# A change to a kernel

A Trainium2 kernel in Tile. Each change is traced through the code before it is run; then its result is given, and at the end why.

## The inputs

From the reference program:

~~~python
D_MODEL = 1024
BATCH = 1
SEQ = 1024
DEPTH = 1
DEC_BATCH = 8
DEC_SEQ = 4
PAST_LEN = 8192
PAGE_SIZE = 128
M_HEADS = 4
M_DK = D_MODEL // 8
M_DV = D_MODEL // 8
M_WIDTH = M_HEADS * M_DV
M_CHUNK = 128
A_HEADS = 8
A_KV_HEADS = 2
A_GROUP = A_HEADS // A_KV_HEADS
A_HEAD_DIM = 64
A_WIDTH = A_HEADS * A_HEAD_DIM
A_KV_WIDTH = A_KV_HEADS * A_HEAD_DIM
WINDOW = 128
ROT_DIM = A_HEAD_DIM // 4
ROPE_THETA = 500000.0
NORM_EPS = 1e-6
IN_SIZES = (M_HEADS * M_DK, M_HEADS * M_DK, M_WIDTH, M_HEADS, M_HEADS, M_WIDTH, M_WIDTH,
            A_WIDTH, A_KV_WIDTH, A_KV_WIDTH, A_WIDTH, D_MODEL, D_MODEL)
IN_COLS = sum(IN_SIZES)
kernel_name = 'hybrid_mlstm_swa_sink_step'
_drawn_inputs = setup_inputs
def setup_inputs(seed: int = 0) -> dict:
    key = jax.random.key(seed)
    ks = jax.random.split(key, 24)
    f32 = jnp.float32
    cw = min(WINDOW, PAST_LEN)
    nrm = lambda k, shape, s: jax.random.normal(k, shape, f32) * s
    b_f = jnp.linspace(3.0, 6.0, M_HEADS, dtype=f32)[None, :] + nrm(ks[17], (DEPTH, M_HEADS), 0.1)
    return {
        'x_prompt': nrm(ks[0], (BATCH, SEQ, D_MODEL), 1.0),
        'x_sample': nrm(ks[1], (DEC_BATCH, DEC_SEQ, D_MODEL), 1.0),
        'state_C': nrm(ks[2], (DEPTH, DEC_BATCH, M_HEADS, M_DK, M_DV), 1.0),
        'state_n': nrm(ks[3], (DEPTH, DEC_BATCH, M_HEADS, M_DK), 1.0),
        'state_m': jax.random.uniform(ks[4], (DEPTH, DEC_BATCH, M_HEADS), f32, 0.0, 2.0),
        'cache_k': nrm(ks[5], (DEPTH, DEC_BATCH, cw, A_KV_HEADS, A_HEAD_DIM), 1.0),
        'cache_v': nrm(ks[6], (DEPTH, DEC_BATCH, cw, A_KV_HEADS, A_HEAD_DIM), 1.0),
        'c_prompt': nrm(ks[7], (BATCH, D_MODEL), 1.0),
        'c_sample': nrm(ks[8], (DEC_BATCH, D_MODEL), 1.0),
        'w_ada': nrm(ks[9], (DEPTH, D_MODEL, 3 * D_MODEL), 0.5 * D_MODEL ** -0.5),
        'b_ada': nrm(ks[10], (DEPTH, 3 * D_MODEL), 0.02),
        'g_norm': 1.0 + nrm(ks[11], (DEPTH, D_MODEL), 0.02),
        'w_in': nrm(ks[12], (DEPTH, D_MODEL, IN_COLS), D_MODEL ** -0.5),
        'b_igate': nrm(ks[13], (DEPTH, M_HEADS), 0.1) - 1.0,
        'b_fgate': b_f,
        'g_mnorm': 1.0 + nrm(ks[14], (DEPTH, M_WIDTH), 0.02),
        'sinks': nrm(ks[15], (DEPTH, A_HEADS), 1.0),
        'w_m_out': nrm(ks[16], (DEPTH, M_WIDTH, D_MODEL), M_WIDTH ** -0.5),
        'w_a_out': nrm(ks[18], (DEPTH, A_WIDTH, D_MODEL), A_WIDTH ** -0.5),
        'w_out': nrm(ks[19], (DEPTH, D_MODEL, D_MODEL), D_MODEL ** -0.5),
        'g_final': 1.0 + nrm(ks[20], (D_MODEL,), 0.02),
    }
def setup_inputs(seed=0):
    import zlib
    import numpy as np
    out = dict(_drawn_inputs(seed))
    spreads = {}
    factors = {}
    for name, (base, spread) in spreads.items():
        noise = np.random.default_rng([zlib.crc32(name.encode()), seed]).standard_normal(out[name].shape)
        drawn = base * np.exp(spread * noise) if base else spread * noise
        out[name] = __import__('jax').numpy.asarray(drawn.astype(out[name].dtype))
    for name, factor in factors.items():
        out[name] = (out[name] * factor).astype(out[name].dtype)
    return out
~~~

## The kernel

This version passes the check below. Parts that the changes do not touch are left out, as marked.

~~~python
from contextlib import ExitStack
import numpy as np
import concourse.bacc as bacc
import concourse.bass as bass
import concourse.tile as tile
from concourse import mybir
from concourse.bass_utils import run_bass_kernel_spmd
F32 = mybir.dt.float32
F32R = mybir.dt.float32r
I32 = mybir.dt.int32
BF16 = mybir.dt.bfloat16
AF = mybir.ActivationFunctionType
# ... lines 13 to 15 left out
DRAM = bass.MemoryType.DRAM
D = 1024
SEQ = 1024
NB = 8
NT = 4
NS = NB * NT
T = SEQ + NS
NH = 4
PAST = 8192
WIN = 128
EPS = 1e-6
NEG = -1e30
KT = D // 128
PIECES = ((0, 384), (384, 384), (768, 288))
# ... lines 30 to 32 left out
def shape_constants():
# ... lines 34 to 66 left out
    sm = np.full((128, 2, WIN + NS), NEG, f)
# ... lines 68 to 72 left out
def job_columns():
    o = np.cumsum([0, 512, 512, 512, 4, 4, 512, 512, 512, 128, 128, 512, 1024])
    mq, mk, mv, mi, mf, mo, mz, aq, ak, av, az, gm, ga = (int(v) for v in o)
# ... lines 76 to 89 left out
class Side:
    def __init__(self, limits):
        self.now = 0.0
        self.streams = {n: {"max": m, "gap": g, "wait": [], "live": [], "next": 0.0} for n, (m, g) in limits.items()}
    def add(self, stream, gen):
        self.streams[stream]["wait"].append(gen)
    def step(self, st, item):
        try:
            item[1] = self.now + next(item[0])
        except StopIteration:
            st["live"].remove(item)
    def tick(self):
        for st in self.streams.values():
            if st["wait"] and len(st["live"]) < st["max"] and self.now >= st["next"]:
                st["live"].append([st["wait"].pop(0), self.now])
                st["next"] = self.now + st["gap"]
            for item in list(st["live"]):
# ... lines 107 to 112 stand in the diff
            while st["wait"] or st["live"]:
                if not st["live"]:
                    st["live"].append([st["wait"].pop(0), self.now])
                item = st["live"][0]
                self.now = max(self.now, item[1])
                self.step(st, item)
def body(tc, a):
    nc = tc.nc
    with ExitStack() as ctx:
        cp = ctx.enter_context(tc.tile_pool(name="cp", bufs=1))
        sp = ctx.enter_context(tc.tile_pool(name="sp", bufs=1))
        ps = ctx.enter_context(tc.tile_pool(name="ps", bufs=1, space=PSUM))
        dp = ctx.enter_context(tc.tile_pool(name="dp", bufs=1, space=DRAM))
        def pg(shape, name):
            return ps.tile(shape, F32, tag="g", bufs=2, name=name)
        def pa(shape, name):
            return ps.tile(shape, F32, tag="a", bufs=2, name=name)
        def pb(shape, name):
            return ps.tile(shape, F32, tag="b", bufs=2, name=name)
# ... lines 132 to 145 stand in the diff
            if last_pe[0] is not None:
                tc.add_manual_dep(i, last_pe[0].name, mybir.DependencyInfo(
                    mybir.DependencyClass.NoSync, mybir.DependencyReason.DATA), reason="order of the products")
            last_pe[0] = i
        def mm(out, lhsT, rhs, start, stop, share=1, more=False):
            n = int(np.prod(rhs.shape[1:]))
            side.now += max(n, 250) / 2400 if rhs.dtype == F32R else max(n * 4 // share, 128) / 2400
            in_order(nc.tensor.matmul(out, lhsT, rhs, start=start, stop=stop, skip_group_check=more))
        def tr(out, in_, idn):
            side.now += 0.11
            in_order(nc.tensor.transpose(out, in_, idn))
        def recip_sqrt(v, shape, name):
            yi = sm(shape, name + "_y", 2)
            w = sm(shape, name + "_w", 2)
# ... lines 160 to 178 left out
        gmn, bada, gnorm = vec[:, 0:4], vec[:, 4:20], vec[:, 20:28]
        def load_x(p):
            kn = 2 if p < 2 else 3
            ts = []
# ... lines 183 to 192 left out
        S.activation(ct, cT, AF.Tanh, scale=0.5)
        V.scalar_tensor_tensor(ct, ct, 1.0, cT, op0=ALU.add, op1=ALU.mult)
# ... lines 195 to 197 left out
        early = sp.tile([128, 16, 512], F32, tag="hl", bufs=1, name="early")
        def ada_load(chunk, name, home=None):
            raws = []
            for kk in range(KT // 2):
                if home is None:
                    raw = zt([128, 2, 512], f"adar_{name}{kk}")
                else:
                    raw = early[:, home + 2 * kk:home + 2 * kk + 2]
# ... lines 206 to 228 left out
        V.tensor_scalar(gmn, gmn, 0.5, None, op0=ALU.mult)
# ... lines 230 to 254 left out
        def x_rs(ps_, sums):
            blocks = [(p, i, min(128, PIECES[p][1] - i * 128)) for p in ps_ for i in range(3)]
# ... lines 257 to 293 left out
        def granule(name, tag, bufs, dt=F32):
            return sp.tile([128, 4, 128], dt, tag=tag, bufs=bufs, name=name)
        def raw_tile(name):
            return granule(name, "wr", 9)
# ... lines 298 to 303 left out
        def split4(raw, name, eng=V):
            hi, lo = granule(f"wh_{name}", "wh", 4, F32R), granule(f"wl_{name}", "wl", 4, F32R)
            S.copy(hi, raw)
            eng.tensor_tensor(lo, raw, hi.bitcast(F32), op=ALU.subtract)
            return hi, lo
# ... lines 309 to 312 left out
        def piece(w, rh, rl, kn, name, p, evac):
            wh, wl = w
# ... lines 315 to 334 left out
        def prefetch(n, eng=V):
            if n is not None and n not in ready:
                if n not in loaded:
                    preload(n)
                ready[n] = split_weights(*loaded.pop(n), eng)
        order = []
        def job_part(n, p, evac, rh=h_hi, rl=h_lo, kn=KT):
            piece(ready[n], rh, rl, kn, f"{n[0]}{n[1]}", p, evac)
        def job(n, evac, rh=h_hi, rl=h_lo, kn=KT):
            prefetch(n)
            i = order.index(n)
            prefetch(order[i + 1] if i + 1 < len(order) else None)
            for p in range(3):
                job_part(n, p, evac, rh, rl, kn)
            del ready[n]
# ... lines 350 to 365 left out
        def gates(zg, bias):
# ... lines 367 to 395 left out
            bp = pb([128, 128], "bp")
# ... lines 397 to 425 left out
            am, bl = row[:, 0:32], row[:, 32:64]
# ... lines 427 to 502 left out
        at = {}
# ... lines 504 to 536 left out
        def kv_turn():
            kT, kTs, vT, vn, kns, vns = (at.pop(n) if n == "vT" else at[n] for n in ("k", "kTs", "vT", "vn", "kns", "vns"))
            for u in range(2):
# ... lines 540 to 542 left out
                S.copy(vn[:, u * 4:u * 4 + 4], tp)
                yield 6.0
            tp = pb([128, 3, 128], "kvtp")
            tr(tp[:, 0], kT[:, SEQ - 128:SEQ], ident)
            tr(tp[:NS, 1], kTs, ident)
            tr(tp[:NS, 2], vT[:, SEQ:T], ident)
# ... lines 549 to 552 left out
            dma(a["k_p"], kl)
            dma(a["v_p"], vn[:, 7])
            dma(a["k_s"][0:124], a["cache_k"][4:128])
# ... lines 556 to 564 stand in the diff
            p = zt([128, 2, 2, 256], "p")
            mx = sm([128, 4], "mx", 3)
            scs = [pa([128, 2, 256], f"sc{g}_{b0}_{kv}") for kv in range(2)]
            for i, lo in enumerate(los):
                c = (b0 + i) * 128
                qc, kc = slice(c, c + 128), slice(c - 128 + lo, c + 128)
                for kv, r in enumerate(half_rows):
                    mm(scs[kv][:, i, lo:], q[r, qc], kT[r, kc], start=True, stop=True, share=2)
            for kv in range(2):
                for i, lo in enumerate(los):
                    V.tensor_tensor_reduce(p[:, kv, i, lo:], scs[kv][:, i, lo:], amask[:, lo:], 1.0, sink[:, kv, g:g + 1],
                                           ALU.add, ALU.max, accum_out=mx[:, 2 * kv + i:2 * kv + i + 1])
            nmx = sm([128, 8], "nmx", 3)
# ... lines 578 to 594 left out
            pT = zt([128, 2, 4, 128], "pT")
            for kv in range(2):
                pt = pb([128, 4, 128], f"pt{g}_{b0}_{kv}")
                for j in range(n0, 4):
                    tr(pt[:, j], p[:, kv, j // 2, j % 2 * 128:j % 2 * 128 + 128], ident)
                if kv:
                    V.tensor_copy(pT[:, kv, n0:], pt[:, n0:])
                else:
                    S.copy(pT[:, kv, n0:], pt[:, n0:])
            yield 4.0
            oT = po([128, 2, 128], f"oT{g}_{b0}")
            for j in range(n0, 4):
                i, hf = divmod(j, 2)
                for kv in range(2):
# ... lines 609 to 618 stand in the diff
                t = rope(q, c0, n, qT)
                if p == 2:
# ... lines 621 to 635 stand in the diff
            smask = ht([128, 2, WIN + NS], "smask")
            sinkr = cp.tile([128, 1], F32, name="sinkr")
            dma(kc, a["cache_k"])
# ... lines 639 to 641 left out
            yield 6.0
            for u in range(2):
                tq = pb([128, 4, 128], f"kctp{u}")
                for j in range(4):
# ... lines 646 to 652 stand in the diff
                    qb = qpad[:, b].rearrange("p k g t -> p (k g t)")
                    r = slice(32 * w, 32 * w + 32)
                    mm(sc[r, u, 0:WIN], qb, kcT[:, b], start=True, stop=True)
                    mm(sc[r, u, WIN:], qb, kTs, start=True, stop=True)
            p = ht([128, 2, WIN + NS], "ps")
            mx = cp.tile([128, 2], F32, name="mxs")
            for u in range(2):
                V.tensor_tensor_reduce(p[:, u], sc[:, u], smask[:, u], 1.0, sinkr, ALU.add, ALU.max,
# ... lines 661 to 673 left out
            pt = pb([128, 4, 128], "pts")
            for u in range(2):
                tr(pt[:, u], p[:, u, 0:WIN], ident)
                tr(pt[:NS, 2 + u], p[:, u, WIN:], ident)
            pT = ht([128, 4, 128], "pTs")
            S.copy(pT[:, 0:2], pt[:, 0:2])
            V.tensor_copy(pT[:NS, 2:4], pt[:NS, 2:4])
            yield 7.0
            o = po([128, NB, 2, 16], "os")
            for b in range(NB):
                u, w = divmod(b, 4)
                ob = o[:, b].rearrange("p k n -> p (k n)")
                mm(ob, vc[:, b], pT[:, u, 32 * w:32 * w + 32], start=True, stop=False)
# ... lines 687 to 698 stand in the diff
        vs = cp.tile([128, NH, NS], F32, name="vs")
        gs = cp.tile([128, NH, NS], F32, name="gs")
        def factors(dot, fl_, ssq, shape, name):
            den = sm(shape, name + "den", 2)
# ... lines 703 to 705 left out
            v = sm(shape, name + "v", 2)
# ... lines 707 to 709 left out
            r = recip_sqrt(v, shape, name + "r")
            V.tensor_tensor(den, den, r, op=ALU.mult)
            return den
        def head_jobs(h):
            q = zt([128, SEQ], f"mq{h}")
            k = zt([128, SEQ], f"mk{h}")
            v = zt([128, SEQ], f"mv{h}")
            def keep(dst, smp, scale, eng):
                def ev(p, acc, c0, n):
                    m = n if p < 2 else 256
                    for o, i in ((dst[:, c0:c0 + m], acc[:, :m]),) + (((smp[:, h], acc[:, 256:288]),) if p == 2 else ()):
                        if eng == "v":
                            V.tensor_copy(o, i)
                        else:
                            S.activation(o, i, AF.Copy, scale=scale)
# ... lines 725 to 750 stand in the diff
            def stage_a(p):
                cs = GROUPS[p]
                m, j0 = len(cs), h * 8 + cs[0]
                c0, w = cs[0] * 128, m * 128
                tk = pb([128, 3, 128], f"tk{h}_{p}")
                for i, c in enumerate(cs):
                    tr(tk[:, i], k[:, c * 128:c * 128 + 128], ident)
                kn = ht([128, 3, 128], "kn")
                S.copy(kn[:, :m], tk[:, :m])
                tv = pb([128, 3, 128], f"tv{h}_{p}")
                for i, c in enumerate(cs):
# ... lines 762 to 766 left out
                for i in range(m):
                    G.tensor_scalar(vw[:, i], vn[:, i], wend[:, j0 + i:j0 + i + 1], None, op0=ALU.mult)
                et = ht([128, 3, 128], "et")
                dma(et[:, :m], st["nmd"][j0:j0 + m].unsqueeze(0).to_broadcast((128, m, 128)))
                G.tensor_tensor(et[:, :m], et[:, :m], cmask.unsqueeze(1).to_broadcast((128, m, 128)), op=ALU.add)
# ... lines 772 to 776 left out
                G.tensor_tensor(qw[:, :m], qw[:, :m], q3, op=ALU.mult)
                w_[p] = kn, vn, vw, et, qw
            def stage_b(p):
# ... lines 780 to 790 stand in the diff
                for i, c in enumerate(cs):
                    Cn = sm([128, 129], "C", 5)
                    if c:
                        V.scalar_tensor_tensor(Cn, chain[-1], dec[:, j0 + i:j0 + i + 1], Un[:, i], op0=ALU.mult, op1=ALU.add)
                    else:
                        V.tensor_copy(Cn, Un[:, i])
                    chain.append(Cn)
                C[0] = chain[-1]
                w_[p] = vn, et, qw, chain
            def stage_c(p):
# ... lines 801 to 810 left out
                ssq = sm([128, 3], "mssq", 2)
                for i in range(m):
                    jk = sm([128, 128], "mjk", 2, BF16)
# ... lines 814 to 818 left out
            def stage_d(p):
                cs = GROUPS[p]
                m = len(cs)
                c0, w = cs[0] * 128, m * 128
                ns = w_.pop(p)
# ... lines 824 to 841 stand in the diff
            an, sxb, fls, wes = st["an"], st["sxb"], st["fls"], st["wes"]
            kn = ht([96, 128], "skn", F32R)
            z2 = ht([NS, 161], "sz2")
            vn, et = z2[:, 0:129], z2[:, 129:161]
            Cs = zt([128, NB, 129], f"Cs{h}")
            dma(Cs[:, :, 0:128], a["state_C"][h])
            dma(Cs[:, :, 128], a["state_n"][:, h])
            tk = pb([128, 2, 128], f"stk{h}")
            tr(tk[:NS, 0], ks[:, h], ident)
            tr(tk[:NS, 1], vs[:, h], ident)
            S.copy(kn[0:32], tk[:NS, 0])
            S.copy(kn[32:64], tk[:NS, 0])
# ... lines 854 to 860 stand in the diff
            V.tensor_tensor(et, et, S_[:NS], op=ALU.mult)
            qd = ht([128, 8, 36], "qd")
            G.memset(qd, 0.0)
            v3 = lambda t: t.rearrange("p (b t) -> p b t", t=NT)
            V.tensor_tensor(qd[:, :, 0:NT], v3(qs[:, h]), v3(sxb[:, h, 1]), op=ALU.mult)
            qf = qd.rearrange("p b r -> p (b r)")
            wm = sm([NS, NB], "wm", 2)
            V.tensor_scalar(wm, cst[:NS, C_BM:C_BM + NB], wes[:, h:h + 1], None, op0=ALU.mult)
            vf = zt([NS, NB, 129], f"vf{h}")
            V.tensor_tensor(vf, vn.unsqueeze(1).to_broadcast((NS, NB, 129)),
                            wm.unsqueeze(2).to_broadcast((NS, NB, 129)), op=ALU.mult)
            vm = zt([96, NB, 129], f"vm{h}", F32R)
            S.copy(vm[0:32], vf)
            V.tensor_tensor(vm[32:64], vf, vm[0:32].bitcast(F32), op=ALU.subtract)
            V.tensor_copy(vm[64:96], vf)
            yield 9.0
            num = po([128, 129], f"sn{h}")
# ... lines 878 to 881 left out
            ns4 = ht([128, 129], "sns4")
            S.copy(ns4, num)
            G.tensor_tensor(Cs, Cs, sxb[:, h, 2, 0:NB].unsqueeze(2).to_broadcast((128, NB, 129)), op=ALU.mult)
# ... lines 885 to 891 stand in the diff
            dma(a["C_s"][h], Cs[:, :, 0:128])
            dma(a["n_s"][:, h], Cs[:, :, 128])
            tot = po([128, 129], f"st{h}")
            mm(tot[:NS], cst[:, C_S32:C_S32 + NS], ns4, start=True, stop=True)
            ns = ht([NS, 129], "sns")
            S.copy(ns, tot[:NS])
            ssq = sm([NS, 1], "sssq", 2)
            jk = sm([128, 128], "mjk", 2, BF16)
            S.activation(jk[:NS], ns[:, 0:128], AF.Square, accum_out=ssq)
            f = factors(ns[:, 128:129], fls[:, h:h + 1], ssq, [NS, 1], "fs")
            V.tensor_scalar(ns[:, 0:128], ns[:, 0:128], f, None, op0=ALU.mult)
# ... lines 903 to 910 stand in the diff
                dma(raw, src[k][:, c])
                S.copy(his[k][:, c], raw)
                V.tensor_tensor(los[k][:, c], raw, his[k][:, c].bitcast(F32), op=ALU.subtract)
        HALF = slice(0, 512), slice(512, SEQ)
        u = [None] * KT
        taD, tmD = ([dp.tile([128, T], F32, name=f"{n}{d}") for d in range(KT)] for n in ("taD", "tmD"))
        def gated(d, src):
            tt = []
            for p, (c0, n) in enumerate(PIECES):
                tt.append(ht([128, 384], f"tg{d}_{p}"))
                dma(tt[p][:, :n], src[d][:, c0:c0 + n])
# ... lines 922 to 924 left out
        def att_out(d, y):
            u[d] = zt([128, T], f"u{d}")
            tt = gated(d, taD)
            def ev(p, acc, c0, n):
                V.scalar_tensor_tensor(u[d][:, c0:c0 + n], tt[p][:, :n], 1.0, acc[:, :n], op0=ALU.add, op1=ALU.mult)
            job(("w_ao", d), ev, *pick(y), 4)
        def mem_out(d, y):
            tt = gated(d, tmD)
            def ev(p, acc, c0, n):
                t, us = tt[p][:, :n], u[d][:, c0:c0 + n]
# ... lines 935 to 990 stand in the diff
                        t = self.raw[c, kh] = raw_tile(f"wr_{n[0]}{n[1]}_{kh}")
                        dma(t, a["w1"][JOBS[n]][:, 4 * kh:4 * kh + 4])
            def samples(self):
                acc = pb([128, 128], "smp")
                for k in range(4):
                    for j in range(4):
                        mm(acc[32 * j:32 * j + 32], c32[:, 4 * (j % 2) + k], self.raw[j // 2, j % 2][:, k],
                           start=(k == 0), stop=(k == 3), share=4)
                self.sums = ht([128, 128], "smps")
                S.copy(self.sums, acc)
# ... lines 1001 to 1093 stand in the diff
                pass
        steps = lambda g, n: [next(g, None) for _ in range(n)]
        def pair(ks, p, accs):
            c0, n = PIECES[p]
            for k in ks:
                for job_, acc in zip(order[:2], accs):
                    wh, wl = ready[job_]
                    o = acc[:, :n]
                    mm(o, wh(k), h_hi(k, c0, n), start=(k == 0), stop=False)
                    mm(o, wh(k), h_lo(k, c0, n), start=False, stop=False)
                    mm(o, wl(k), h_hi(k, c0, n), start=False, stop=(k == KT - 1))
# ... lines 1105 to 1108 left out
        half = range(4), range(4, KT)
# ... lines 1110 to 1130 left out
        hl = sp.tile([128, KT, T], F32R, tag="hl", bufs=1, name="hl")
        acc = [(pg([128, 384], "g_ak0"), po([128, 384], "g_av0")),
               (po([128, 384], "g_ak1"), pa([128, 384], "g_av1")),
               (pa([128, 384], "g_ak2"), pg([128, 384], "g_av2"))]
# ... lines 1135 to 1166 left out
        for p, (c0, n) in enumerate(PIECES):
# ... lines 1168 to 1173 left out
        def ada_gate():
# ... lines 1175 to 1179 left out
            for j in range(2):
# ... lines 1181 to 1184 left out
                yield from ada_rows(raws, f"ga{j}", mS)
                for dst, n, c in ((gbD, 128, slice(0, 128)), (gsD, NS, slice(128, 160))):
                    gb = ht([128, 512], f"gb{j}")[:n]
                    dma(gb, a["b_gate"][:, cj].to_broadcast((n, 512)))
                    gp = pb([128, 512], f"gp{j}")[:n]
# ... lines 1190 to 1193 left out
                    yield 3.0
            dma(c32, hD[:, :, SEQ:T])
        for h in range(NH):
# ... lines 1197 to 1226 stand in the diff
        ymx = [[ymt[:, x, k] for k in range(4)] for x in range(2)]
        for d in range(KT):
            att_out(d, yax)
            if d % 2:
                split(ymD, *ymx, d // 2)
        wo_h = sp.tile([128, KT, D], F32R, tag="hh", bufs=1, name="wo_h")
        wo_l = []
        for d in range(KT):
            mem_out(d, ymx)
            wo_l.append(zt([128, D], f"wo_l{d}", F32R))
            for i in range(2):
                raw = raw_tile(f"wo{d}_{i}").rearrange("p k n -> p (k n)")
                c = HALF[i]
# ... lines 1240 to 1242 left out
        misc = sp.tile([128, KT, D], F32, tag="hl", bufs=1, name="misc")
# ... lines 1244 to 1257 left out
        def last_norm(tb, xb, n, ss, parts):
# ... lines 1259 to 1265 left out
            lo, hi = slice(0, 512), slice(512, D)
# ... lines 1267 to 1332 left out
    tiles = lambda m, kn: m.reshape(kn, 128, -1, 128).transpose(2, 1, 0, 3)
# ... lines 1334 to 1351 left out
        "w_ao": tiles(np.asarray(i["w_a_out"])[0][arows], 4),
# ... lines 1353 to 1374 left out
def unpack(r):
    kv = lambda t: np.ascontiguousarray(t.transpose(1, 0, 2)).reshape(1, NB, 128, 2, 64)
# ... lines 1377 to 1389 left out
~~~

## The check

Each version is built for the chip and then run in the instruction-level simulator with its race detector on. The run must end, and the outputs must be finite and agree with the reference within bounds. A version can fail by a data race, a semaphore race, a deadlock, NaN or inf, wrong values, a read of memory that it has not written, or a refusal by the build. The simulator fills memory that was never written with NaN and refuses most reads of bytes that still belong to an earlier tile. Tile gives a tile its slot at its first write; tiles of one tag take their slots in the order in which the code first writes them, while other ready work may be reordered; a deadlock over slots is found when the kernel is built. The race detector takes semaphore waits and drains, with what follows from them, as order. Queue order serves between TensorE's matmuls and transposes, except in the row-tile case below; on another engine it does not order a compute instruction's write after an earlier compute instruction's read, whatever the distance. It also counts as data races, when nothing orders them, two engines on one PSUM bank and 32-partition quadrant, reads included; two matmuls from different row tiles of one tiling mode into one bank and quadrant; and two Pool instructions in which different Q7 cores both read or both write the same 16 partitions, the cores being counted from each operand's start partition. A wait on an engine's compute instruction covers its earlier compute instructions. Most reads of SBUF or PSUM bytes last written under another tensor's name are refused, padding included.

## Change 1, to the kernel above

~~~diff
--- before.py
+++ after.py
@@ -107,6 +107,10 @@
                 if self.now >= item[1]:
                     self.step(st, item)
                     break
+    def until(self, done):
+        while not done():
+            self.now += 0.1
+            self.tick()
     def finish(self, *names):
         for n in names:
             st = self.streams[n]
@@ -132,14 +136,14 @@
         def po(shape, name):
             return ps.tile(shape, F32, tag="o", bufs=2, name=name)
         def zt(shape, name, dt=F32):
-            return sp.tile(shape, dt, tag="z", bufs=16, name=name)
+            return sp.tile(shape, dt, tag="z", bufs=15, name=name)
         def ht(shape, name, dt=F32):
-            return sp.tile(shape, dt, tag="half", bufs=10, name=name)
+            return sp.tile(shape, dt, tag="half", bufs=12, name=name)
         def sm(shape, name, bufs=3, dt=F32):
             return sp.tile(shape, dt, tag=name, bufs=bufs, name=name)
         V, S, G = nc.vector, nc.scalar, nc.gpsimd
         dma = nc.sync.dma_start
-        side = Side({"m": (1, 0.0), "a": (2, 6.0), "x": (1, 0.0), "s": (2, 17.0)})
+        side = Side({"m": (1, 0.0), "a": (2, 6.0), "x": (1, 0.0), "s": (1, 36.0)})
         last_pe = [None]
         def in_order(ins):
             i = getattr(ins, "ins", ins)
@@ -556,9 +560,10 @@
             dma(a["v_s"][0:124], a["cache_v"][4:128])
             dma(a["k_s"][124:128].rearrange("t b e -> b t e"), kns)
             dma(a["v_s"][124:128].rearrange("t b e -> b t e"), vns)
-        ya = [None] * 4
+        oD = [dp.tile([128, SEQ], F32, name=f"oD{g}") for g in range(4)]
+        osm = cp.tile([128, NH, NS], F32, name="osm")
         yaD = [dp.tile([128, T], F32, name=f"yaD{g}") for g in range(4)]
-        def unit(g, q, s, b0):
+        def unit(g, q, b0):
             kT, vn, sink = at["k"], at["vn"], at["sink"]
             los = [128 if b == 0 else 0 for b in (b0, b0 + 1)]
             n0 = 1 if b0 == 0 else 0
@@ -609,10 +614,11 @@
                     r = slice(64 * kv, 64 * kv + 64)
                     mm(oT[r, i], vn[:, b0 + i - 1 + hf, r], pT[:, kv, j], start=(hf == 0 or b0 + i == 0), stop=(hf == 1))
             c0 = b0 * 128
-            V.tensor_tensor(s[:, c0:c0 + 256], oT.rearrange("p c e -> p (c e)"), s[:, c0:c0 + 256], op=ALU.mult)
+            o = ht([128, 256], "ot")
+            V.tensor_copy(o, oT.rearrange("p c e -> p (c e)"))
+            dma(oD[g][:, c0:c0 + 256], o)
         def queries(g):
             qT = zt([128, SEQ], f"q{g}")
-            s = zt([128, T], f"s{g}")
             def ev_q(p, acc, c0, n):
                 q = ht([128, 384], "aq")[:, :n]
                 S.activation(q, acc[:, :n], AF.Copy, scale=0.125)
@@ -621,15 +627,9 @@
                     v3 = lambda x, r: x[r, 256:288].rearrange("p (b t) -> p b t", t=NT)
                     for kv, r in enumerate(half_rows):
                         V.tensor_tensor(at["qpad"][r, :, kv, g], v3(q, r), v3(t, r), op=ALU.add)
-            def ev_z(p, acc, c0, n):
-                t = ht([128, 384], "zt")
-                S.activation(t[:, :n], acc[:, :n], AF.Tanh, scale=0.5)
-                V.scalar_tensor_tensor(s[:, c0:c0 + n], t[:, :n], 1.0, acc[:, :n], op0=ALU.add, op1=ALU.mult)
             job(("aq", g), ev_q)
-            job(("az", g), ev_z)
-            ya[g] = s
             for b0 in (0, 2, 4, 6):
-                side.add("a", unit(g, qT, s, b0))
+                side.add("a", unit(g, qT, b0))
         def sample_attention():
             qpad, vns, kTs = at["qpad"], at["vns"], at["kTs"]
             kc, vc, kcT = (zt([128, 8, 128], n) for n in ("kc", "vc", "kcT"))
@@ -646,7 +646,7 @@
                     tr(tq[:, j], kc[:, u * 4 + j], ident)
                 S.copy(kcT[:, u * 4:u * 4 + 4], tq)
                 yield 3.0
-            sc = pa([128, 2, WIN + NS], "scs")
+            sc = po([128, 2, WIN + NS], "scs")
             for u in range(2):
                 for w in range(4):
                     b = u * 4 + w
@@ -687,12 +687,8 @@
                 mm(ob, vns, pT[:NS, 2 + u, 32 * w:32 * w + 32], start=False, stop=True)
             for kv in range(2):
                 r = slice(64 * kv, 64 * kv + 64)
-                for g in range(4):
-                    ys = ya[g][r, SEQ:T].rearrange("p (b t) -> p b t", t=NT)
-                    V.tensor_tensor(ys, o[r, :, kv, g * NT:(g + 1) * NT], ys, op=ALU.mult)
-            for g in range(4):
-                dma(yaD[g], ya[g])
-                ya[g] = None
+                V.tensor_copy(osm[r].rearrange("p g (b t) -> p b g t", t=NT), o[r, :, kv].rearrange("p b (g t) -> p b g t", t=NT))
+        yhD = [dp.tile([128, SEQ], F32, name=f"yhD{h}") for h in range(NH)]
         ymD = [dp.tile([128, T], F32, name=f"ymD{h}") for h in range(NH)]
         qs = cp.tile([128, NH, NS], F32, name="qs")
         ks = cp.tile([128, NH, NS], F32, name="ks")
@@ -725,26 +721,13 @@
                 return ev
             job(("mq", h), keep(q, qs, float(128 ** -0.5), "s"))
             job(("mk", h), keep(k, ks, 1.0, "s"))
-            job(("mv", h), keep(v, vs, 1.0, "v"))
-            gt = zt([128, T], f"mg{h}")
-            def ev_o(p, acc, c0, n):
-                S.activation(gt[:, c0:c0 + n], acc[:, :n], AF.Tanh, scale=0.5)
-            def ev_z(p, acc, c0, n):
-                t = ht([128, 384], "mzt")
-                S.activation(t[:, :n], acc[:, :n], AF.Tanh, scale=0.5)
-                V.scalar_tensor_tensor(t[:, :n], t[:, :n], 1.0, acc[:, :n], op0=ALU.add, op1=ALU.mult)
-                go = gt[:, c0:c0 + n]
-                V.scalar_tensor_tensor(go, go, 1.0, t[:, :n], op0=ALU.add, op1=ALU.mult)
-                if p == 2:
-                    G.tensor_copy(gs[:, h], gt[:, SEQ:T])
             if h == NH - 1:
                 side.finish("a", "x")
                 side.add("x", sum_blocks())
-            job(("mo", h), ev_o)
-            job(("mz", h), ev_z)
-            side.add("m", head(h, q, k, v, gt))
+            job(("mv", h), keep(v, vs, 1.0, "v"))
+            side.add("m", head(h, q, k, v))
         heads_done = []
-        def head(h, q, k, v, gt):
+        def head(h, q, k, v):
             an, wend, dec, fl = st["an"], st["wend"], st["dec"], st["fl"]
             C = [None]
             w_ = {}
@@ -780,11 +763,11 @@
                 cs = GROUPS[p]
                 m, j0 = len(cs), h * 8 + cs[0]
                 kn, vn, vw, et, qw = w_[p]
-                S_ = pa([128, 3, 128], f"S{h}_{p}")
+                S_ = po([128, 3, 128], f"S{h}_{p}")
                 for i, c in enumerate(cs):
                     mm(S_[:, i], k[:, c * 128:c * 128 + 128], q[:, c * 128:c * 128 + 128], start=True, stop=True)
                 V.tensor_tensor(et[:, :m], et[:, :m], S_[:, :m], op=ALU.mult)
-                Un = pa([128, 3, 129], f"U{h}_{p}")
+                Un = po([128, 3, 129], f"U{h}_{p}")
                 for i in range(m):
                     mm(Un[:, i], kn[:, i], vw[:, i], start=True, stop=True)
                 chain = [C[0]]
@@ -824,18 +807,19 @@
                 ty = pb([128, 3, 128], f"ty{h}_{p}")
                 for i in range(m):
                     tr(ty[:, i], ns[:, i, 0:128], ident)
-                V.scalar_tensor_tensor(gt[:, c0:c0 + w], ty[:, :m].rearrange("p c e -> p (c e)"), gmn[:, h:h + 1],
-                                       gt[:, c0:c0 + w], op0=ALU.mult, op1=ALU.mult)
+                y = ht([128, 384], "yt")[:, :w]
+                S.activation(y, ty[:, :m].rearrange("p c e -> p (c e)"), AF.Copy, scale=gmn[:, h:h + 1])
+                dma(yhD[h][:, c0:c0 + w], y)
             for fn, p, lag in ((stage_a, 0, 6.0), (stage_b, 0, 6.5), (stage_c, 0, 0.5), (stage_a, 1, 9.0),
                                (stage_b, 1, 2.0), (stage_d, 0, 1.0), (stage_c, 1, 2.0), (stage_a, 2, 7.0),
                                (stage_b, 2, 2.5), (stage_d, 1, 3.0), (stage_c, 2, 11.0), (stage_d, 2, 3.0)):
                 fn(p)
                 yield lag
-            dma(ymD[h][:, 0:SEQ], gt[:, 0:SEQ])
             dma(a["C_p"][h], C[0][:, 0:128])
             dma(a["n_p"][:, h:h + 1], C[0][:, 128:129])
             heads_done.append(h)
             if h == NH - 1:
+                side.add("s", sample_attention())
                 for i in range(NH):
                     side.add("s", sample_head(i))
         def sample_head(h):
@@ -854,7 +838,7 @@
             V.tensor_tensor(kn[64:96], tk[:NS, 0], kn[0:32].bitcast(F32), op=ALU.subtract)
             V.tensor_copy(vn[:, 0:128], tk[:NS, 1])
             G.memset(vn[:, 128:129], 1.0)
-            S_ = pa([128, NS], f"sS{h}")
+            S_ = po([128, NS], f"sS{h}")
             mm(S_[:NS], ks[:, h], qs[:, h], start=True, stop=True)
             V.tensor_tensor(et, sxb[:NS, h, 0], cst[:NS, C_CS:C_CS + NS], op=ALU.add)
             S.activation(et, et, AF.Exp, bias=an[:NS, 32 + h:33 + h])
@@ -885,7 +869,7 @@
             yield 0.0
             Cf, vmf = Cs.rearrange("p b e -> p (b e)"), vm.rearrange("p b e -> p (b e)")
             for b0 in range(0, 1032, 344):
-                up = pa([128, 344], f"sU{h}_{b0}")
+                up = pb([128, 344], f"sU{h}_{b0}")
                 mm(up, kn, vmf[:, b0:b0 + 344], start=True, stop=True)
                 V.tensor_tensor(Cf[:, b0:b0 + 344], Cf[:, b0:b0 + 344], up, op=ALU.add)
                 yield 3.0
@@ -903,8 +887,7 @@
             yield 13.0
             ty = pb([128, NS], f"sty{h}")
             tr(ty, ns[:, 0:128], ident[:NS, :NS])
-            V.scalar_tensor_tensor(gs[:, h], ty, gmn[:, h:h + 1], gs[:, h], op0=ALU.mult, op1=ALU.mult)
-            dma(ymD[h][:, SEQ:T], gs[:, h])
+            V.tensor_scalar(gs[:, h], ty, gmn[:, h:h + 1], None, op0=ALU.mult)
         def split(src, his, los, k):
             for c in HALF + (slice(SEQ, T),):
                 raw = ht([128, 512], "yr")[:, :c.stop - c.start]
@@ -935,56 +918,65 @@
                 V.scalar_tensor_tensor(t, t, 1.0, acc[:, :n], op0=ALU.add, op1=ALU.mult)
                 (G if d > 5 else V).tensor_tensor(us, us, t, op=ALU.add)
             job(("w_mo", d), ev, *pick(y), 4)
-        blocks = {}
+        blocks, formed = {}, []
         def block(kh, th):
             return [tuple(x[:, 4 * kh + k, HALF[th]] for x in (hh, hl)) for k in range(4)]
         def block_load(names, k):
             ts = []
             for kh, th in names:
-                ts.append(raw_tile(f"hb{kh}{th}_{k}").rearrange("p k n -> p (k n)"))
+                ts.append(ht([128, 512], f"hb{kh}{th}_{k}"))
                 dma(ts[-1], hD[:, 4 * kh + k, HALF[th]])
             return ts
         def block_split(n, k, t):
             hi, lo = blocks[n][k]
             S.copy(hi, t)
             V.tensor_tensor(lo, t, hi.bitcast(F32), op=ALU.subtract)
+        def block_tiles(n, k):
+            if k % 2 == 0:
+                hi, lo = (zt([128, 2, 512], f"{n}{x}{k}", F32R) for x in "hl")
+                blocks[n] += [(hi[:, j], lo[:, j]) for j in range(2)]
         def sum_blocks():
-            while 2 not in heads_done:
-                yield 1.0
             for n in ("t2", "t3", "t4"):
                 blocks[n] = []
             for k in range(4):
-                t1, t3, t4, t2 = block_load(((0, 0), (0, 1), (1, 0), (1, 1)), k)
-                if k % 2 == 0:
-                    for n in ("t2", "t3", "t4"):
-                        hi, lo = (zt([128, 2, 512], f"{n}{x}{k}", F32R) for x in "hl")
-                        blocks[n] += [(hi[:, j], lo[:, j]) for j in range(2)]
-                yield 4.0
-                G.tensor_tensor(t1, t3, t1, op=ALU.subtract)
-                G.tensor_tensor(t3, t2, t3, op=ALU.subtract)
+                b11, b12, b22 = block_load(((0, 0), (0, 1), (1, 1)), k)
+                block_tiles("t2", k)
+                block_tiles("t3", k)
                 yield 3.0
-                G.tensor_tensor(t2, t2, t1, op=ALU.subtract)
-                block_split("t3", k, t3)
+                G.tensor_tensor(b22, b22, b12, op=ALU.subtract)
+                G.tensor_tensor(b11, b11, b22, op=ALU.add)
                 yield 2.0
-                G.tensor_tensor(t4, t4, t2, op=ALU.subtract)
-                block_split("t2", k, t2)
-                yield 2.0
-                block_split("t4", k, t4)
+                block_split("t3", k, b22)
+                yield 1.0
+                block_split("t2", k, b11)
+            formed.append("t2")
         def sum_block_1():
-            blocks["b11"], blocks["b21"], blocks["b22"] = block(0, 0), block(1, 0), block(1, 1)
-            blocks["t1"] = block(0, 1)
             for k in range(4):
                 t1, t3 = block_load(((0, 0), (0, 1)), k)
-                yield 4.0
+                yield 3.0
                 G.tensor_tensor(t1, t3, t1, op=ALU.subtract)
-                yield 2.5
+                yield 1.5
                 block_split("t1", k, t1)
-        PRODUCTS = ("b11", "t2", "b21", "t3", "t1", "t4", "b22")
+            formed.append("t1")
+        def sum_block_4():
+            while 2 not in heads_done:
+                yield 1.0
+            for k in range(4):
+                b21, = block_load(((1, 0),), k)
+                block_tiles("t4", k)
+                yield 2.0
+                for x in blocks["t2"][k]:
+                    G.tensor_tensor(b21, b21, x.bitcast(F32), op=ALU.subtract)
+                yield 3.0
+                block_split("t4", k, b21)
+            formed.append("t4")
+        OPERANDS = {1: "b11", 2: "b21", 3: "b22", 4: "t4", 5: "t1", 6: "t2", 7: "t3"}
         class Pair:
-            def __init__(self, names):
-                self.names = names
-                self.raw = {}
-                self.w = {}
+            def __init__(self, kind, i):
+                self.kind, self.i = kind, i
+                self.names = kind.names(i)
+                self.name = f"{kind.__name__}{i}"
+                self.raw, self.w, self.held = {}, {}, {}
             def load(self):
                 for c, n in enumerate(self.names):
                     for kh in range(2):
@@ -1001,93 +993,150 @@
             def samples_end(self):
                 o = pb([128, 64], "smpo")
                 mm(o, self.sums, cst[:, C_S64:C_S64 + 64], start=True, stop=True)
-                return o
+                self.kind.samples(self, o.rearrange("p (c s) -> p c s", c=2))
             def first_sums(self):
-                self.s1 = raw_tile("ws1")
-                G.tensor_tensor(self.s1, self.raw[1, 0], self.raw[1, 1], op=ALU.add)
+                self.raw["s1"] = raw_tile("ws1")
+                G.tensor_tensor(self.raw["s1"], self.raw[1, 0], self.raw[1, 1], op=ALU.add)
                 G.tensor_tensor(self.raw[1, 0], self.raw[0, 0], self.raw[1, 0], op=ALU.subtract)
+                G.tensor_tensor(self.raw[0, 0], self.raw["s1"], self.raw[0, 0], op=ALU.subtract)
             def split(self, i):
                 r = self.raw
-                t = (r[0, 0], r[0, 0], r[0, 1], r[1, 0], self.s1, r[1, 1], r[0, 1])[i]
-                self.w[i] = split4(t, f"{self.names[0][0]}{self.names[0][1]}p{i}")
-                if i == 0:
-                    G.tensor_tensor(r[0, 0], self.s1, r[0, 0], op=ALU.subtract)
+                t = {1: r[0, 0], 2: r[0, 1], 3: r[0, 1], 4: r[1, 1], 5: r.get("s1"), 6: r[0, 0], 7: r[1, 0]}[i]
+                self.w[i] = split4(t, f"p{self.name}_{i}_")
                 if i == 2:
                     G.tensor_tensor(r[0, 1], r[0, 1], r[0, 0], op=ALU.subtract)
-        def block_products(pairs, evac, evac_samples, last):
-            jobs = [Pair(n) for n in pairs]
-            def split_ahead(n, i):
-                n, i = (n, i) if i < 7 else (n + 1, i - 7)
-                if n < len(jobs):
-                    jobs[n].split(i)
+            def done(self, c, th, *src):
+                self.kind.evac(self, c, th, *src)
+        def tanh_of(self, src, name):
+            t = ht([128, 512], name)
+            if len(src) == 2:
+                V.tensor_tensor(t, src[0], src[1], op=ALU.add)
+                S.activation(t, t, AF.Tanh, scale=0.5)
+            else:
+                S.activation(t, src[0], AF.Tanh, scale=0.5)
+            return t
+        def silu_of(self, src, name):
+            t = ht([128, 512], name)
+            z = src[0]
+            if len(src) == 2:
+                z = ht([128, 512], name + "z")
+                V.tensor_tensor(z, src[0], src[1], op=ALU.add)
+            S.activation(t, z, AF.Tanh, scale=0.5)
+            V.scalar_tensor_tensor(t, t, 1.0, z, op0=ALU.add, op1=ALU.mult)
+            return t
+        def times(t, src, c, name):
+            o = ht([128, 512], name)
+            dma(o, src[:, c])
+            G.tensor_tensor(t, t, o, op=ALU.mult)
+        class gate:
+            names = lambda d: (("ga", d), ("gm", d))
+            def evac(self, c, th, *src):
+                t = tanh_of(self, src, "gt")
+                dma((taD, tmD)[c][self.i][:, HALF[th]], t)
+            def samples(self, o):
+                t = sm([128, 2, NS], "gts", 2)
+                S.activation(t, o, AF.Tanh, scale=0.5)
+                for c in range(2):
+                    dma((taD, tmD)[c][self.i][:, SEQ:T], t[:, c])
+        class query_gate:
+            names = lambda i: (("az", 2 * i), ("az", 2 * i + 1))
+            def evac(self, c, th, *src):
+                g = 2 * self.i + c
+                t = silu_of(self, src, "zt")
+                times(t, oD[g], HALF[th], "zo")
+                dma(yaD[g][:, HALF[th]], t)
+            def samples(self, o):
+                t = sm([128, 2, NS], "gts", 2)
+                S.activation(t, o, AF.Tanh, scale=0.5)
+                V.scalar_tensor_tensor(t, t, 1.0, o, op0=ALU.add, op1=ALU.mult)
+                for c in range(2):
+                    g = 2 * self.i + c
+                    V.tensor_tensor(t[:, c], t[:, c], osm[:, g], op=ALU.mult)
+                    dma(yaD[g][:, SEQ:T], t[:, c])
+        class head_gate:
+            names = lambda h: (("mo", h), ("mz", h))
+            def evac(self, c, th, *src):
+                self.held[c, th] = (silu_of if c else tanh_of)(self, src, f"hg{c}")
+                if (1 - c, th) in self.held:
+                    g, z = self.held.pop((0, th)), self.held.pop((1, th))
+                    V.scalar_tensor_tensor(z, g, 1.0, z, op0=ALU.add, op1=ALU.mult)
+                    times(z, yhD[self.i], HALF[th], "hy")
+                    dma(ymD[self.i][:, HALF[th]], z)
+            def samples(self, o):
+                h = self.i
+                t = sm([128, 2, NS], "gts", 2)
+                S.activation(t, o, AF.Tanh, scale=0.5)
+                V.scalar_tensor_tensor(t[:, 1], t[:, 1], 1.0, o[:, 1], op0=ALU.add, op1=ALU.mult)
+                V.scalar_tensor_tensor(t[:, 0], t[:, 0], 1.0, t[:, 1], op0=ALU.add, op1=ALU.mult)
+                V.tensor_tensor(t[:, 0], t[:, 0], gs[:, h], op=ALU.mult)
+                dma(ymD[h][:, SEQ:T], t[:, 0])
+        def block_products(jobs, hook):
+            flat = [(0, 1)]
+            for n in range(len(jobs)):
+                flat += [(n, i) for i in ((5, 6, 2, 7) if n else (6, 2, 7, 5))]
+                if n + 1 < len(jobs):
+                    flat.append((n + 1, 1))
+                flat += [(n, 3), (n, 4)]
+            def split_ahead(j):
+                if j < len(flat):
+                    jobs[flat[j][0]].split(flat[j][1])
+            bank = lambda pool, name: pool([128, 512], name)
             jobs[0].load()
             yield
             jobs[0].samples()
+            split_ahead(0)
             jobs[0].first_sums()
-            jobs[0].split(0)
-            jobs[0].split(1)
+            split_ahead(1)
             yield
-            for n, job_ in enumerate(jobs):
+            X, W, Y, Z, NX = None, None, None, None, None
+            for j, (n, i) in enumerate(flat):
+                job_ = jobs[n]
                 nxt = jobs[n + 1] if n + 1 < len(jobs) else None
-                bank = {}
-                for i, bn in enumerate(PRODUCTS):
-                    if i == 0 and nxt:
-                        nxt.load()
-                    if i == 4 and nxt:
+                hook(n, i)
+                if i == 6 and nxt:
+                    nxt.load()
+                split_ahead(j + 2)
+                if i == 1:
+                    o = NX = bank(pg, "bx")
+                elif i == 5:
+                    o = Z = bank(pa, "bz")
+                else:
+                    o = {2: X, 3: W, 4: Y, 6: W, 7: Y}[i]
+                new = i in (1, 5)
+                wh, wl = job_.w.pop(i)
+                for k in range(4):
+                    bh, bl = blocks[OPERANDS[i]][k]
+                    mm(o, wh[:, k], bh, start=(new and k == 0), stop=False, more=not new)
+                    mm(o, wh[:, k], bl, start=False, stop=False, more=not new)
+                    mm(o, wl[:, k], bh, start=False, stop=(k == 3), more=not new)
+                    if k < 3:
+                        side.tick()
+                if i == 6:
+                    Y = bank(pa, "by")
+                    S.copy(Y, W)
+                    job_.samples_end()
+                elif i == 2:
+                    job_.done(0, 0, X)
+                    if nxt:
+                        nxt.samples()
                         nxt.first_sums()
-                    if nxt is None:
-                        last(i)
-                    split_ahead(n, i + 2)
-                    key = (0, 1, 0, 2, 3, 2, 3)[i]
-                    new = key not in bank
-                    if new:
-                        bank[key] = (pg if key % 2 == 0 else pa)([128, 512], f"bp{i}")
-                    o = bank[key]
-                    wh, wl = job_.w.pop(i)
-                    for k in range(4):
-                        bh, bl = blocks[bn][k]
-                        mm(o, wh[:, k], bh, start=(new and k == 0), stop=False, more=not new)
-                        mm(o, wh[:, k], bl, start=False, stop=False, more=not new)
-                        mm(o, wl[:, k], bh, start=False, stop=(k == 3), more=not new)
-                        if k < 3:
-                            side.tick()
-                    if i == 0:
-                        p1 = ht([128, 512], "p1")
-                        S.copy(p1, o)
-                        evac_samples(n, job_.samples_end())
-                    elif i == 1:
-                        u2 = p1
-                        V.tensor_tensor(u2, p1, o, op=ALU.add)
-                    elif i == 2:
-                        evac(n, 0, 0, None, o)
-                        if nxt:
-                            nxt.samples()
-                    elif i == 3:
-                        u3 = ht([128, 512], "u3")
-                        V.tensor_tensor(u3, u2, o, op=ALU.add)
-                    elif i == 4:
-                        evac(n, 1, 1, u3, o)
-                    elif i == 5:
-                        evac(n, 1, 0, u2, o)
-                    else:
-                        evac(n, 0, 1, u2, o)
-                    side.tick()
-        def gate_evac(d, c, th, base, o):
-            t = ht([128, 512], f"gt{d}") if c == th == 0 or c > th else base
-            if base is None:
-                S.activation(t, o, AF.Tanh, scale=0.5)
-            else:
-                V.tensor_tensor(t, base, o, op=ALU.add)
-                S.activation(t, t, AF.Tanh, scale=0.5)
-            dma((taD, tmD)[c][d][:, HALF[th]], t)
-        def gate_samples(d, o):
-            t = sm([128, 2, NS], "gts", 2)
-            S.activation(t, o.rearrange("p (c s) -> p c s", c=2), AF.Tanh, scale=0.5)
-            for c in range(2):
-                dma((taD, tmD)[c][d][:, SEQ:T], t[:, c])
+                elif i == 5:
+                    p5 = ht([128, 512], "p5")
+                    S.copy(p5, Z)
+                elif i == 3:
+                    job_.done(0, 1, p5, W)
+                elif i == 4:
+                    job_.done(1, 0, Y)
+                if i == (7 if n else 5):
+                    job_.done(1, 1, p5, Y)
+                if i == 3 or j == 0:
+                    X = NX
+                    W = bank(pg, "bw")
+                    S.copy(W, X)
+                side.tick()
         order += [("ak", 0), ("av", 0)]
         for h in range(NH):
-            order += [(n, h) for n in ("aq", "az", "mq", "mk", "mv", "mo", "mz")]
+            order += [(n, h) for n in ("aq", "mq", "mk", "mv")]
         order += [None] + [(n, d) for n in ("w_ao", "w_mo") for d in range(KT)]
         def run(gen):
             for _ in gen:
@@ -1197,30 +1246,33 @@
             if h == 1:
                 side.add("x", ada_gate())
             queries(h)
-            if h == NH - 1:
-                side.add("a", sample_attention())
             head_jobs(h)
+        blocks["b11"], blocks["b21"], blocks["b22"] = block(0, 0), block(1, 0), block(1, 1)
+        blocks["t1"] = block(0, 1)
         side.add("x", sum_block_1())
+        side.add("s", sum_block_4())
         yax, ymx = [[], []], []
-        uses = {}
-        def last_pair(i):
-            if i == 2:
+        pairs = [Pair(gate, d) for d in range(KT)] + [Pair(query_gate, i) for i in range(2)] + [Pair(head_gate, h) for h in range(NH)]
+        def hook(n, i):
+            if n == 0 and i in (6, 5, 4):
+                side.until(lambda: {6: "t2", 5: "t1", 4: "t4"}[i] in formed)
+            if n == len(pairs) - NH and i == 1:
                 side.finish("m", "s")
-                for k in range(2):
-                    for x in range(2):
-                        yax[x].append(zt([128, T], f"ya{x}{k}", F32R))
-                    split(yaD, *yax, k)
-            if i == 4:
-                for k in range(2, 4):
-                    for x in range(2):
-                        yax[x].append(zt([128, T], f"ya{x}{k}", F32R))
-                    split(yaD, *yax, k)
-                prefetch(("w_ao", 0))
-        gates = block_products([(("ga", d), ("gm", d)) for d in range(KT)], gate_evac, gate_samples, last_pair)
-        next(gates)
-        next(gates)
-        side.finish("x")
-        for _ in gates:
+            if n == len(pairs) - 1:
+                if i == 5:
+                    load_ya(0, 2)
+                if i == 7:
+                    load_ya(2, 4)
+                    prefetch(("w_ao", 0))
+        def load_ya(k0, k1):
+            for k in range(k0, k1):
+                for x in range(2):
+                    yax[x].append(zt([128, T], f"ya{x}{k}", F32R))
+                split(yaD, *yax, k)
+        work = block_products(pairs, hook)
+        next(work)
+        next(work)
+        for _ in work:
             pass
         banks[:] = [pg, pg, pa, pa]
         ymt = sp.tile([128, 2, 4, T], F32R, tag="hl", bufs=1, name="ymt")
~~~

### Trace

1. Hunks in order.
- `Side.until`: new host loop that ticks streams.
- `zt` 16 to 15 slots, `ht` 10 to 12; stream "s" now (1, 36.0).
- `unit`: output goes to `oD` through a half tile "ot"; `queries` drops the `az` job.
- `scs`, `S`, `U`, `sS` move from `pa` to `po`; `sU` from `pa` to `pb`.
- `sample_attention` writes new `osm`; it is now queued after the last head.
- `head_jobs`/`head` drop gate tiles; `y` goes to `yhD`; `gs` becomes the plain head output.
- `sum_blocks`, `sum_block_1`, new `sum_block_4`: B-side operands, half and z tiles.
- `Pair` and the classes `gate`, `query_gate`, `head_gate`; silu/tanh evacuation.
- `block_products`: flat list, PSUM accumulators X, W, Y, Z, NX, copies between banks.
- Tail: `pairs`, `hook`, `load_ya`.

2. Slots of z. The t2, t3, t4 tiles are 4 each, 12 in all. Are 15 enough? t2 and t3 (8) plus q, k, v of heads 2 and 3 make 14. `sum_block_4` waits on `while 2 not in heads_done`, so t4 meets only head 3: 12 + 3 = 15. Sample attention (kc, vc, kcT) follows head 3, again 15, and stream "s" has one live item. `load_ya(0, 2)` at the last pair's i = 5 asks for 4 with 3 free; the fourth waits for t2, last read by product 6, whose weights were split at an earlier turn. No cycle appears there.

3. PSUM slots in `pg`. First turn: NX takes one, then `X = NX` and `W = bank(pg, "bw")` takes the other. NX for pair 1 comes at flat index 5, after product 2 has evacuated X. The next W comes after product 3 has evacuated W. In `pa`, Y appears at product 6 and Z at 5; `p5` frees Z. At most two live per tag.

4. Algebra. Names: A11 = raw[0,0], A12 = raw[0,1], A21 = raw[1,0], A22 = raw[1,1]. `first_sums` makes s1 = A21 + A22, raw[1,0] = A11 − A21, raw[0,0] = s1 − A11. `sum_blocks` gives t3 = B22 − B12 and t2 = B11 + t3. t4 = B21 − t2, so product 4 is added. X = M1 + M2, W = M1 + M6 + M3 (with p5), Y = M1 + M6 + M7 + M4: the Winograd scheme, right provided each product gets its own operand. Product 1 must multiply the original A11, since X and W both start from it.

5. Does product 1 always see A11? `split(1)` takes `r[0, 0]`, and `first_sums` overwrites that tile. Pair 0: `split_ahead(0)` is traced before `jobs[0].first_sums()`, so it is right.

6. Pair 1. The flat list begins 0:(0,1), 1:(0,6), 2:(0,2), 3:(0,7), 4:(0,5), 5:(1,1), 6:(0,3), 7:(0,4), 8:(1,5). Each turn calls `split_ahead(j + 2)`. At j = 1 `nxt.load()` loads pair 1 and the split is 3:(0,7). At j = 2 the split is 4:(0,5); the products run, and then `elif i == 2` calls `nxt.first_sums()`, which sets pair 1's raw[0,0] to s1 − A11. Only at j = 3 does `split_ahead(5)` call `jobs[1].split(1)`, which copies raw[0,0]. That is S2, not A11. Tile keeps program order for dependent accesses to this tile, so every schedule reads the changed value.

7. Middle and last pairs. For n ≥ 1 the order is 5, 6, 2, 7, (n+1,1), 3, 4. With product 2 at index p, the next pair's product 1 is at p + 2 and its split is called at the start of turn p, ahead of `first_sums` at its end. Pairs 2 to 13 are right. The only pair broken is pair 1, because pair 0 puts 5 after 7 and so pushes (1,1) one turn later.

8. Effect. Pair 1 is `Pair(gate, 1)`, names ("ga", 1) and ("gm", 1). Its X holds S2·B11 + A12·B21, and W and Y inherit the same wrong M1, so all four 128 by 512 prompt blocks of both gates in block d = 1 are wrong. They pass through tanh into `taD[1]` and `tmD[1]`, and from there scale the attention and memory outputs. S2 = A21 + A22 − A11 is of the same size as A11, so the error is of order one in finite numbers. `samples` reads the raw tiles before `first_sums`, so the sample columns are unaffected.

9. Written-bits under the seeded banks. `S.copy(W, X)` is followed by matmuls with start=False. The PSUM page of the Trainium skill states that ScalarE writes neither set nor clear the bits, and that a matmul without first_mm overwrites where the bit is clear, while first_mm clears the bits of the whole bank on the 32-partition quadrants that the matmul writes. What did the earlier user leave? Head jobs work on `PIECES` of at most 384 columns; `acc` tiles such as g_ak0 are [128, 384]. If that bank's last group started with first_mm, columns 384 to 511 have clear bits, and product 6 would replace M1 there. The body of `piece` is left out, so the exact bank history is not fixed on paper. If it holds, the outcome is also wrong finite values. Later turns find all 512 bits set.

10. Raw tiles, 9 slots. Pair n's four, its s1 and the next four make nine; the next s1 needs one of their slots free, such as that of pair n's raw[0,0]. Its last read is `r[0, 1] - r[0, 0]` in `split(2)`, traced before. Closed.

11. New reads. `oD` is complete through `side.finish("a", "x")`; `osm` is read at pair 8's samples. Stream "s" has eight pairs, about 18 units each by `side.now`, before it, while `side.finish("m", "s")` comes only at (10,1). That order rests on the side timing, yet the margin is large.

12. New operands. `tensor_tensor(t, src[0], src[1])` takes p5 from SBUF and one PSUM bank; Pool ops in `times` and `sum_block_4` touch SBUF only. Legal.

13. Ranking. Step 6 is certain on every schedule and finite; step 9 is probable and gives the same class; step 11 is unlikely. The build should complete, the run should end, and the comparison should fail because gate pair 1 multiplied S2 in place of A11.

Verdict before the run: it gives wrong values (chance of passing: 4 in 100).

### Result

The version deadlocked.

~~~text
DeadlockException: Deadlock detected!
Tile wo_l7_8490 (needed by I-8494, InstTensorTensor from kernel.py::1294) is waiting for a slot of tag 'z' of pool 'sp' (bufs=15); all of that tag's slots are held by u0_7488, u1_7543, u2_7610, u3_7665, u4_7732, u5_7787, u6_7854, u7_7909, wo_l0_8034, wo_l1_8100, wo_l2_8166, wo_l3_8232, wo_l4_8298, wo_l5_8364, wo_l6_8430.
Tile wos31_8726 (needed by I-8727, InstDMACopy from kernel.py::1335) is waiting for a slot of tag 'wr' of pool 'sp' (bufs=9); all of that tag's slots are held by wo7_0_8491, wo7_1_8495, wos00_8712, wos01_8714, wos10_8716, wos11_8718, wos20_8720, wos21_8722, wos30_8724.
Tile u2wh0_8729 (needed by I-8731, InstTensorCopy from kernel.py::1362) is waiting for a slot of tag 'wh' of pool 'sp' (bufs=4); all of that tag's slots are held by u0wh0_8504, u0wh4_8514, u1wh0_8607, u1wh4_8617.
If the tiles on a line above must be live at the same time, raise bufs= for their tag or give some of them another tag.
  line 1439, in kernel: nc = build(d)
  line 1424, in build: with tile.TileContext(nc) as tc:
~~~

## Trying a fix

The message says that `wo_l7` wants a `z` slot while `u0` to `u7` and `wo_l0` to `wo_l6` hold all 15. `zt([128, T], f"u{d}")` and `zt([128, D], f"wo_l{d}", F32R)` make 8 + 8 = 16 tiles, and the last products likely need every one together. The stalled `wr` and `wh` tiles stand behind them. The cut from `bufs=16` to `bufs=15` set it off. A repair must supply the sixteenth slot, likely without more space: a `z` slot is 4224 bytes, two `half` slots 4096, `osm` 512. Restoring 16 and 10 and moving `osm` to DRAM gives the passing total. Steps 6 and 9 name two value faults hidden behind this one; `first_sums` must follow the next split of product 1, and the first seeded banks need all 512 bits set.

~~~diff
--- before.py
+++ after.py
@@ -137,7 +137,7 @@
             return ps.tile(shape, F32, tag="o", bufs=2, name=name)
         def zt(shape, name, dt=F32):
-            return sp.tile(shape, dt, tag="z", bufs=15, name=name)
+            return sp.tile(shape, dt, tag="z", bufs=16, name=name)
         def ht(shape, name, dt=F32):
-            return sp.tile(shape, dt, tag="half", bufs=12, name=name)
+            return sp.tile(shape, dt, tag="half", bufs=10, name=name)
         def sm(shape, name, bufs=3, dt=F32):
             return sp.tile(shape, dt, tag=name, bufs=bufs, name=name)
@@ -562,5 +562,5 @@
             dma(a["v_s"][124:128].rearrange("t b e -> b t e"), vns)
         oD = [dp.tile([128, SEQ], F32, name=f"oD{g}") for g in range(4)]
-        osm = cp.tile([128, NH, NS], F32, name="osm")
+        osm = dp.tile([128, NH, NS], F32, name="osm")
         yaD = [dp.tile([128, T], F32, name=f"yaD{g}") for g in range(4)]
         def unit(g, q, b0):
@@ -686,7 +686,9 @@
                 mm(ob, vc[:, b], pT[:, u, 32 * w:32 * w + 32], start=True, stop=False)
                 mm(ob, vns, pT[:NS, 2 + u, 32 * w:32 * w + 32], start=False, stop=True)
+            y = ht([128, NH, NS], "osy")
             for kv in range(2):
                 r = slice(64 * kv, 64 * kv + 64)
-                V.tensor_copy(osm[r].rearrange("p g (b t) -> p b g t", t=NT), o[r, :, kv].rearrange("p b (g t) -> p b g t", t=NT))
+                V.tensor_copy(y[r].rearrange("p g (b t) -> p b g t", t=NT), o[r, :, kv].rearrange("p b (g t) -> p b g t", t=NT))
+            dma(osm, y)
         yhD = [dp.tile([128, SEQ], F32, name=f"yhD{h}") for h in range(NH)]
         ymD = [dp.tile([128, T], F32, name=f"ymD{h}") for h in range(NH)]
@@ -1052,5 +1054,7 @@
                 for c in range(2):
                     g = 2 * self.i + c
-                    V.tensor_tensor(t[:, c], t[:, c], osm[:, g], op=ALU.mult)
+                    x = ht([128, NS], "osx")
+                    dma(x, osm[:, g])
+                    V.tensor_tensor(t[:, c], t[:, c], x, op=ALU.mult)
                     dma(yaD[g][:, SEQ:T], t[:, c])
         class head_gate:
@@ -1114,4 +1118,6 @@
                 if i == 6:
                     Y = bank(pa, "by")
+                    if n == 0:
+                        mm(Y, wh[:, 3], bh, start=True, stop=True)
                     S.copy(Y, W)
                     job_.samples_end()
@@ -1120,4 +1126,6 @@
                     if nxt:
                         nxt.samples()
+                elif i == 7:
+                    if nxt:
                         nxt.first_sums()
                 elif i == 5:
@@ -1133,4 +1141,6 @@
                     X = NX
                     W = bank(pg, "bw")
+                    if j == 0:
+                        mm(W, wh[:, 3], bh, start=True, stop=True)
                     S.copy(W, X)
                 side.tick()
~~~

Sixteen `z` slots hold the eight `u` and eight `wo_l` tiles, and the space returns to the passing version's. Pair 1's product 1 is now split before its sums, and the first `W` and `Y` add onto their seeds. The main new risk is `half` at 10: a head's six tiles, the sums' tiles, `smps` and a gate tile come close to ten in the first turns. The stream timing of `osm` is a smaller risk. A pass is somewhat more likely than not. Chance of passing: 62 in 100.

The patched version passed the check.

The run confirms that the slot fault is gone; the patched version was not run on a chip. The patch cures it and gives up the two added `half` slots and the on-chip `osm`. No run tested the DRAM `osm`, the moved `first_sums` or the two priming products alone, so none is proven necessary. Against "name two value faults": step 9 left its bank history open, and its priming guesses at left-out lines.

## Why change 1 failed

The deciding rule is the check's own: a tile waits at its first write until a slot of its tag is free, and a deadlock over slots is found when the kernel is built. The count of sixteen comes from two unchanged loops at the tail. The last reads of `u` and `wo_l` stand in left-out lines; that these tiles hold their slots together is read from the message, which lists fifteen as held and `wo_l7` as waiting. Before the change `tag="z", bufs=16` protected those lines, with exactly one slot for each tile and none to spare.

On a chip. The build stops while the instructions are being ordered, so no program exists and nothing reaches a chip.

The trace in hindsight. No step visited the tail's `u` and `wo_l` lines. Step 2 ran the `z` count through heads, sample attention and `load_ya`, then stopped, though step 1 had recorded the cut from 16 to 15. Step 13's "The build should complete" rested on that partial count.

Steps 6 and 8 carried the forecast. A recount of `flat` still puts `jobs[1].split(1)` at j = 3, after `nxt.first_sums()` at j = 2. The first run stopped before any value was computed, and the patched version moves `first_sums`. Step 13 ranked it first, but a build deadlock comes before any value.

Step 9 left its bank history open, so step 13's "probable" was unsupported. The patched version primes both banks, and its pass does not settle the question.

To carry over. When a change lowers `bufs` of a shared tag, count the live tiles in every phase that uses the tag, including unchanged loops at the end of the kernel, before weighing numerical faults.
